# A change to a kernel

A Trainium2 kernel in Tile for eight cores. Each change is traced through the code before it is run; then its result is given, and at the end why.

## The inputs

From the reference program:

~~~python
D_MODEL = 2048
BATCH = 1
SEQ = 256
DEPTH = 1
D_FF = 5632
A_HEADS = 8
A_HEAD_DIM = 128
Q_LORA = 512
KV_LORA = 256
IDX_HEADS = 16
IDX_DIM = 128
TOPK_MAX = 256
Q_BLOCK = 128
B_HEADS = 8
B_HEAD_DIM = 128
CONV_WIDTH = 4
CHUNK = 64
B_WIDTH = B_HEADS * B_HEAD_DIM
D_MIX = A_HEADS * A_HEAD_DIM + B_WIDTH
IN_SPLITS = (Q_LORA, KV_LORA, IDX_DIM, IDX_HEADS, B_WIDTH, B_WIDTH, B_WIDTH, B_WIDTH, B_HEADS, B_HEADS)
D_IN = sum(IN_SPLITS)
DEEPNORM_ALPHA = (2.0 * DEPTH) ** 0.25
DEEPNORM_BETA = (8.0 * DEPTH) ** -0.25
EPS = 1e-6
kernel_name = 'hybrid_dsa_gdn_macaron_block'
~~~

The reference program's inputs, by name, type and shape, before any split over the cores:

~~~text
x: bfloat16 [1, 256, 2048]
ffn1_w_gate: bfloat16 [1, 2048, 5632]
ffn1_w_up: bfloat16 [1, 2048, 5632]
ffn1_w_down: bfloat16 [1, 5632, 2048]
ln1_g: bfloat16 [1, 2048]
ln1_b: bfloat16 [1, 2048]
w_in: bfloat16 [1, 2048, 5024]
q_norm_g: bfloat16 [1, 512]
kv_norm_g: bfloat16 [1, 256]
w_uq: bfloat16 [1, 512, 8, 128]
w_uk: bfloat16 [1, 8, 128, 256]
w_uv: bfloat16 [1, 8, 256, 128]
w_q_idx: bfloat16 [1, 512, 2048]
k_idx_ln_g: bfloat16 [1, 128]
k_idx_ln_b: bfloat16 [1, 128]
conv_w: bfloat16 [1, 4, 3072]
a_log: bfloat16 [1, 8]
dt_bias: bfloat16 [1, 8]
o_norm_g: bfloat16 [1, 128]
w_out: bfloat16 [1, 2048, 2048]
ln2_g: bfloat16 [1, 2048]
ln2_b: bfloat16 [1, 2048]
ffn2_w_gate: bfloat16 [1, 2048, 5632]
ffn2_w_up: bfloat16 [1, 2048, 5632]
ffn2_w_down: bfloat16 [1, 5632, 2048]
ln3_g: bfloat16 [1, 2048]
ln3_b: bfloat16 [1, 2048]
~~~

## The kernel

This version passes the check below. Parts that the changes do not touch are left out, as marked.

~~~python
from concourse import mybir
import concourse.bass as bass
A8 = ("core_a", "core_b", "hbm")
BF = mybir.dt.bfloat16
F32 = mybir.dt.float32
I32 = mybir.dt.int32
ALU = mybir.AluOpType
ACTF = mybir.ActivationFunctionType
AX = mybir.AxisListType
GROUPS = [list(range(8))]
ALPHA = 2.0 ** 0.25
EPS = 1e-6
NEG = -1.0e30
MARK = -3.0e38
def input_shard_spec():
    return {
        "ffn1_w_gate": (None, None, A8),
        "ffn1_w_up": (None, None, A8),
        "ffn1_w_down": (None, A8, None),
        "ffn2_w_gate": (None, None, A8),
        "ffn2_w_up": (None, None, A8),
        "ffn2_w_down": (None, A8, None),
        "a_log": (None, A8),
        "dt_bias": (None, A8),
        "w_out": (None, None, A8),
    }
def kernel(tc, ins, outs):
    nc = tc.nc
    V, S, P, T, Q = nc.vector, nc.scalar, nc.gpsimd, nc.tensor, nc.sync
# ... lines 30 to 36 left out
    ):
        def psA(shape, dt=F32, name="psa"):
            return pp.tile(shape, dt, name=name, tag="A", bufs=3)
        def psG(shape, dt=F32, name="psg"):
            return pp.tile(shape, dt, name=name, tag="G", bufs=3)
        def psB(shape, dt=F32, name="psb"):
            return pp.tile(shape, dt, name=name, tag="B", bufs=2)
        class Arena:
            def __init__(self):
                self.at = 0
                self.off = {}
            def tile(self, shape, dt, name, at=None, tag=None):
                n = 1
                for v in shape[1:]:
                    n *= v
                n = (n * (2 if dt == BF else 4) + 31) // 32 * 32
                if at is None:
                    o = self.at
                    self.at += n
                else:
                    o = at if isinstance(at, int) else self.off[at]
                self.off[name] = o
                return ar.tile(shape, dt, name=name, tag=name, offset=o)
        ap = Arena()
        hhs = [ap.tile([128, 6, 2, 256], BF, "hh1"), None]
        zzs = [ap.tile([128, 2, 4, 2, 64], F32, "zz1"), None, None]
        hT = ap.tile([128, 2, 8, 16, 16], BF, "hT")
        h1 = ap.tile([128, 16, 32], F32, "h1")
        h2 = ap.tile([128, 16, 32], F32, "h2")
        kva = ap.tile([128, 8, 3, 32], F32, name="kva")
        oaa = ap.tile([128, 8, 256], BF, name="oaa")
        oba = ap.tile([128, 8, 256], BF, name="oba")
        md = ap.tile([128, 8, 64], F32, name="md")
        gab = ap.tile([128, 8, 32], F32, name="gab")
        STAGE = ap.at
        class Comm:
            def __init__(self, *outs):
                self.cm = tc.collective(replica_groups=GROUPS, shared_outs=list(outs), sems=len(outs))
                self.cc = self.cm.__enter__()
                self.sems = list(self.cc.sems)
            def _go(self, dst, src, **kw):
                r = self.sems.pop(0)
                inc = self.cc.remote_dma_broadcast_einops(dst, src, remote_sem=r, **kw)
                self.cc.wait_inc(r, inc, acquire=[dst])
                if not self.sems:
                    self.cm.__exit__(None, None, None)
            def a2a(self, dst, src):
                self._go(dst, src, rearrange="R p S f -> S p R f")
            def allgather(self, dst, src):
                self._go(dst, src, repeat="R p f -> S p R f")
        SYNC = mybir.DependencyInfo(mybir.DependencyClass.Sync, mybir.DependencyReason.DATA)
        NOSYNC = mybir.DependencyInfo(mybir.DependencyClass.NoSync, mybir.DependencyReason.DATA)
        inflight = []
        def load(depth=2, after=None, **kw):
            d = Q.dma_start(**kw)
            if after is not None:
                tc.add_manual_dep(d.ins, after.ins.name, SYNC, reason="load gate")
            if depth and len(inflight) >= depth:
                tc.add_manual_dep(d.ins, inflight[-depth].ins.name, SYNC, reason="load depth")
            inflight.append(d)
            return d
        wz = cp.tile([128, 512], BF, name="wz")
        P.memset(wz[:], 0.0)
        def warm(n, ps_new=None):
            pz_ = (ps_new or psG)([128, 512], name="wps")
            for _ in range(n):
                tc.keep_in_program_order(T.matmul(pz_[:], wz[:, 0:128], wz[:], start=True, stop=True))
        pid_q = Q.partition_id()
        pid_v = V.partition_id()
        xtok = ap.tile([128, 2, 2048], BF, name="xtok")
# ... lines 107 to 110 left out
        def ffn_weights(pref, dup, depth):
            wx = r1.tile([128, 16, 768], BF, name=pref + "wx", tag=pref + "wx", offset=0)
            wy = [r1.tile([128, 4, 640], BF, name=f"{pref}wy{c}", tag=f"{pref}wy{c}", offset=24576 + 5120 * c) for c in range(4)]
            wd = r1.tile([128, 6, 2048], BF, name=pref + "wd", tag=pref + "wd", offset=46080)
            sg, su = [ins[pref + n][0].rearrange("(k p) f -> p k f", p=128) for n in ("_w_gate", "_w_up")]
            def ld_x(kc, part, k0=0, k1=4, gate=None):
                ks = slice(kc * 4 + k0, kc * 4 + k1)
                if part:
                    load(depth, gate, out=wx[:, ks, 448:768], in_=su[:, ks, 384:704])
                else:
                    load(depth, gate, out=wx[:, ks, 0:448], in_=sg[:, ks, 0:448])
            def ld_y(kc, part, k0=0, k1=4, gate=None):
                ks = slice(kc * 4 + k0, kc * 4 + k1)
                if part:
                    load(depth, gate, out=wy[kc][:, k0:k1, 0:256], in_=sg[:, ks, 448:704])
                else:
                    load(depth, gate, out=wy[kc][:, k0:k1, 256:640], in_=su[:, ks, 0:384])
            dsrc = ins[pref + "_w_down"][0]
            def ld_d(c, gate=None):
                cs = slice(c * 512, (c + 1) * 512)
                load(depth, gate, out=wd[:, 0:3, cs], in_=dsrc[0:384, cs].rearrange("(k p) f -> p k f", p=128))
                load(depth, gate, out=wd[:, 3:5, cs], in_=dsrc[448:704, cs].rearrange("(k p) f -> p k f", p=128))
                load(depth, gate, out=wd[0:64, 5, cs], in_=dsrc[384:448, cs])
                if True:
                    load(depth, gate, out=wd[64:128, 5, cs], in_=dsrc[384:448, cs])
# ... lines 136 to 154 left out
                def load_y(kc, gate):
                    ld_y(kc, 0, gate=gate)
                    ld_y(kc, 1, gate=gate)
                return wx, wy, wd, lambda gate: [ld_d(c, gate) for c in q4], load_y
            return wx, wy, wd
        wuk = wp.tile([128, 8, 256], BF, name="wuk")
# ... lines 161 to 163 left out
        dxi = ap.tile([128, 128], I32, name="dxi")
        P.iota(dxi[:], pattern=[[1, 128]], base=0, channel_multiplier=-1)
        dx = ap.tile([128, 128], F32, name="dx")
        V.tensor_copy(dx[:], dxi[:])
        idf = cp.tile([128, 128], F32, name="idf")
        V.tensor_scalar(idf[:], dx[:], 0.0, None, ALU.is_equal)
        idb = cp.tile([128, 128], BF, name="idb")
        V.tensor_copy(idb[:], idf[:])
        warm(5)
        xT = ap.tile([128, 16, 256], BF, name="xT")
        xo = ap.tile([128, 16, 32], BF, name="xo")
# ... lines 175 to 181 left out
        vec = ap.tile([128, 128], BF, name="vec")
# ... lines 183 to 195 left out
        alog = cp.tile([128, 1], BF, name="alog")
        S.dma_start(out=alog[:], in_=ins["a_log"][:, :].to_broadcast([128, 1]))
        dtb = cp.tile([128, 1], BF, name="dtb")
        S.dma_start(out=dtb[:], in_=ins["dt_bias"][:, :].to_broadcast([128, 1]))
        ixi = ap.tile([128, 128], I32, name="ixi")
        P.iota(ixi[:], pattern=[[1, 128]], base=0, channel_multiplier=0)
        ipi = ap.tile([128, 128], I32, name="ipi")
        P.iota(ipi[:], pattern=[[0, 128]], base=0, channel_multiplier=1)
        xri = ap.tile([128, 128], I32, name="xri")
        V.tensor_tensor(xri[:], ixi[:], ipi[:], ALU.bitwise_xor)
        xr = ap.tile([128, 128], F32, name="xr")
        V.tensor_copy(xr[:], xri[:])
        ones_ln = cp.tile([128, 128], F32, name="ones_ln")
        P.memset(ones_ln[:], 1.0 / 2048)
        ones_lb = cp.tile([128, 128], BF, name="ones_lb")
        P.memset(ones_lb[:], 1.0 / 2048)
        ones_f = cp.tile([128, 128], F32, name="ones_f")
        P.memset(ones_f[:], 1.0)
        ones_b = cp.tile([128, 128], BF, name="ones_b")
        P.memset(ones_b[:], 1.0)
        ones_o = cp.tile([128, 128], BF, name="ones_o")
        P.memset(ones_o[:], 1.0 / 128)
        epsc = cp.tile([128, 1], F32, name="epsc")
        P.memset(epsc[:], EPS)
        epsc4 = cp.tile([128, 1], F32, name="epsc4")
        P.memset(epsc4[:], 4 * EPS)
        onec = ones_f[:, 0:1]
        same = cp.tile([128, 128], F32, name="same")
        V.tensor_scalar(same[:], xr[:], 64.0, None, ALU.is_lt)
        tri = cp.tile([128, 128], F32, name="tri")
        V.scalar_tensor_tensor(tri[:], dx[:], 0.0, same[:], ALU.is_ge, ALU.mult)
        trl = ap.tile([128, 128], F32, name="trl")
        V.scalar_tensor_tensor(trl[:], dx[:], 0.0, same[:], ALU.is_le, ALU.mult)
        mT = cp.tile([128, 128], F32, name="mT")
        V.tensor_scalar(mT[:], tri[:], -NEG, NEG, ALU.mult, ALU.add)
        mL = cp.tile([128, 128], F32, name="mL")
        V.tensor_scalar(mL[:], trl[:], NEG, -NEG, ALU.mult, ALU.add)
        MT = ap.tile([128, 128], F32, name="MT")
        V.scalar_tensor_tensor(MT[:], dx[:], 0.0, xr[:], ALU.is_gt, ALU.mult)
        lev = cp.tile([128, 6, 128], BF, name="lev")
        geb = ap.tile([128, 7, 128], BF, name="geb")
# ... lines 237 to 240 left out
        m1 = cp.tile([128, 128], F32, name="m1")
        V.tensor_scalar(m1[:], xr[:], 1.0, None, ALU.is_equal)
        V.scalar_tensor_tensor(m1[:], dx[:], 0.0, m1[:], ALU.is_lt, ALU.mult)
        rep = cp.tile([128, 128], F32, name="rep")
        repi = ap.tile([128, 128], I32, name="repi")
# ... lines 246 to 248 left out
        wti = ap.tile([128, 480], I32, name="wti")
        P.iota(wti[:], pattern=[[0, 480]], base=0, channel_multiplier=1)
        V.tensor_scalar(wti[:], wti[:], 31, None, ALU.bitwise_and)
        wtu = ap.tile([128, 480], I32, name="wtu")
        P.iota(wtu[:], pattern=[[-1, 480]], base=224, channel_multiplier=0)
        wtf = ap.tile([128, 480], F32, name="wtf")
        V.tensor_tensor(wtf[:], wti[:], wtu[:], ALU.add)
        dist = ap.tile([128, 256], F32, name="dist")
        V.tensor_copy(dist[:], wtf[:, bass.ds(pid_v * (-32) + 224, 256)])
        nsl = cp.tile([128, 2], F32, name="nsl")
        for h in range(8):
            P.memset(nsl[(h % 4) * 32:(h % 4) * 32 + 32, h // 4:h // 4 + 1], -(2.0 ** -(h + 1)))
        cm = cp.tile([128, 256], F32, name="cm")
        V.tensor_scalar(cm[:], dist[:], 0.0, NEG, ALU.is_lt, ALU.mult)
        biasA = cp.tile([128, 2, 256], F32, name="biasA")
        for g in range(2):
            V.scalar_tensor_tensor(biasA[:, g, :], dist[:], nsl[:, g:g + 1], cm[:], ALU.mult, ALU.add)
        nidf = cp.tile([128, 128], F32, name="nidf")
        V.tensor_scalar(nidf[:], idf[:], -1.0, None, ALU.mult)
        vT = cp.tile([128, 128], F32, name="vT")
        diag = cp.tile([128, 12, 128], BF, name="diag")
        dtf = cp.tile([128, 1], F32, name="dtf")
        nexpa = cp.tile([128, 1], F32, name="nexpa")
        def late_consts():
            pv = psB([128, 128], BF, name="pv")
            T.transpose(pv[:], vec[:], idb[:])
            V.tensor_copy(vT[:], pv[:])
            for i in range(12):
                P.tensor_scalar(diag[:, i, :], idb[:], vT[:, CONV0 + i:CONV0 + i + 1], None, ALU.mult)
            tc.keep_in_program_order(S.activation(nexpa[:], alog[:], ACTF.Exp))
            V.tensor_scalar(nexpa[:], nexpa[:], -1.0, None, ALU.mult)
            V.tensor_copy(dtf[:], dtb[:])
        def vcol(nm):
            r, n = vrow[nm]
            return vT[:, r:r + n]
        V.tensor_copy(xo[:], xT[:, :, bass.ds(pid_v * 32, 32)])
        startup.__exit__(None, None, None)
        def tables():
            tc.keep_in_program_order(S.preload_act_table_set("natural_log_exp_and_others"))
        def ffn(w, rhs, hl, send, fold, ks=tuple(range(16)), perm=(0, 1, 2, 3)):
            wx, wy, wd = w
            hh = hhs[0] if hl else ap.tile([128, 6, 2, 256], BF, "hh2", at="hh1")
            if not hl:
                P.memset(hh[64:128, 5, 0, :], 0.0)
            def group_mm(js, ps_new):
                pss = [ps_new([128, 2, 256], name="gu") for _ in js]
                for k in ks:
                    for j, ps in zip(js, pss):
                        if j == 5:
                            T.matmul(ps[:, 0, :], wx[:, k, 384:512], rhs(k), start=(k == ks[0]), stop=(k == ks[-1]))
                            continue
                        if j < 3:
                            wg_, wu_ = wx[:, k, j * 128:(j + 1) * 128], wy[k // 4][:, k % 4, 256 + j * 128:384 + j * 128]
                        else:
                            wg_, wu_ = wy[k // 4][:, k % 4, (j - 3) * 128:(j - 2) * 128], wx[:, k, 512 + (j - 3) * 128:640 + (j - 3) * 128]
                        T.matmul(ps[:, 0, :], wg_, rhs(k), start=(k == ks[0]), stop=False, skip_group_check=True)
                        T.matmul(ps[:, 1, :], wu_, rhs(k), start=False, stop=(k == ks[-1]), skip_group_check=True)
                return pss
            def hidden(j, ps):
                n = 128 if j < 5 else 64
                sg = rot.tile([128, 256], F32, name="sg", bufs=2)
                S.activation(sg[0:n], ps[0:n, 0, :], ACTF.Silu)
                up = ps[:, 1, :] if j < 5 else ps[64:128, 0, :]
                if hl:
                    h = rot.tile([128, 256], F32, name="hf", bufs=2)
# ... lines 314 to 330 left out
            for i, (hf, c, q0, q1) in enumerate(UNITS):
# ... lines 332 to 336 left out
                    def tok(n, j, l):
                        return hh[0:n, j, l, :].rearrange("p (r h t) -> p h r t", h=2, t=16)[:, hf]
# ... lines 339 to 351 left out
                for n, batch in enumerate(batches):
                    for j, out, l, r, first in batch:
                        T.matmul(out, l, r, start=(j == 0 and first), stop=(j == 5), skip_group_check=True)
                    if n == 0 and i == 1:
                        continue
                    u = n - 1 if i == 1 else i
                    send(u, units[u][0])
                    for _ in range({3: 1, 4: 2, 5: 1, 6: 1}.get(i, 0)):
                        pending.pop(0)()
                    pending += [fold(v) for v in ((6, 7, 8) if u == 8 else (u,) if u < 6 else ())]
            return pending, dn_order
        UNITS = ((0, 0, 0, 4), (0, 1, 0, 4), (0, 2, 0, 4), (0, 3, 0, 4), (1, 0, 0, 4), (1, 1, 0, 4), (1, 2, 0, 4), (1, 3, 0, 2), (1, 3, 2, 4))
        def square(i, o, z):
            if i < 7:
                V.tensor_tensor(o, z, z, ALU.mult)
            else:
                S.activation(o, z, ACTF.Square)
        def ln_chunk(zz, i, psts):
            hf, c, q0, q1 = UNITS[i]
            qs = slice(q0 * 16, q1 * 16)
            square(i, zz[:, hf, c, 1, qs], zz[:, hf, c, 0, qs])
            return lambda: T.matmul(psts[hf][:, :, qs], ones_ln[:], zz[:, hf, c, :, qs], start=(c == 0), stop=(c == 3 and q1 == 4), skip_group_check=True)
        def ln_chunk_b(zz, i, psts):
            hf, c, q0, q1 = UNITS[i]
            qs = slice(q0 * 16, q1 * 16)
            zb = rot.tile([128, 2, 64], BF, name="zb", bufs=4)
            square(i, zb[:, 1, qs], zz[:, hf, c, 0, qs])
            V.tensor_copy(zb[:, 0, qs], zz[:, hf, c, 0, qs])
            def go():
                for q in range(q0, q1):
                    T.matmul(psts[hf][:], ones_lb[:], zb[:, :, q * 16:(q + 1) * 16], start=(c == 0 and q == 0), stop=(c == 3 and q == 3))
            return go
        def ln_finish(zz, pst, g, b, epst, dests, wide=False, nt=16, split=1):
            st = rot.tile([128, 2, 32], F32, name="st")[:, :, 0:nt]
            if wide:
                sti = V.tensor_reduce(st, pst[:].rearrange("p a (q t) -> p a t q", q=4), AX.X, ALU.add)
            else:
                sti = V.tensor_copy(st, pst[:])
            tc.keep_in_program_order(sti)
            mu = st[:, 0, :]
            var = rot.tile([128, 32], F32, name="var")[:, 0:nt]
            V.tensor_tensor(var, mu, mu, ALU.mult)
            V.tensor_tensor(var, st[:, 1, :], var, ALU.subtract)
            rs = rot.tile([128, 32], F32, name="rs")[:, 0:nt]
            tc.keep_in_program_order(S.activation(rs, var, ACTF.Ln, bias=epst[:]))
            tc.keep_in_program_order(S.activation(rs, rs, ACTF.Exp, scale=-0.5))
            u = rot.tile([128, 512], F32, name="zg", bufs=1)[:, 0:16 * nt].rearrange("p (c q t) -> p c q t", c=4, q=4)
            zc = zz[:, :, 0, :].rearrange("p c (q t) -> p c q t", q=4)
            def vec_(v, q0, q1, c0, c1):
                return v.rearrange("p (c q) -> p c q", q=4)[:, c0:c1, q0:q1].unsqueeze(3).to_broadcast([128, c1 - c0, q1 - q0, nt])
            def tok(v, q0, q1, c0, c1):
                return v.unsqueeze(1).unsqueeze(1).to_broadcast([128, c1 - c0, q1 - q0, nt])
            order = tc.manual_schedule(engines={mybir.EngineType.DVE, mybir.EngineType.Pool})
            order.__enter__()
            for q0, q1, out, then in dests:
                for eng, c0, c1 in ((P, 0, split), (V, split, 4))[0 if split else 1:]:
                    a = (q0, q1, c0, c1)
                    uu = u[:, c0:c1, q0:q1, :]
                    eng.tensor_tensor(uu, zc[:, c0:c1, q0:q1, :], tok(mu, *a), ALU.subtract)
                    eng.tensor_tensor(uu, uu, vec_(g, *a), ALU.mult)
                    eng.tensor_tensor(uu, uu, tok(rs, *a), ALU.mult)
                    if isinstance(out, list):
                        for h_, o_ in enumerate(out):
                            qq = slice(h_ * 2, h_ * 2 + 2)
                            eng.tensor_tensor(o_[:, c0:c1], uu[:, :, qq], vec_(b, *a)[:, :, qq], ALU.add)
                    else:
                        eng.tensor_tensor(out[:, c0:c1], uu, vec_(b, *a), ALU.add)
                then()
            order.__exit__(None, None, None)
            return u
        def ln_full(h, u, b):
            hp = h.rearrange("p (c a b) t -> p c a b t", a=2, b=2)
            up = u.rearrange("p c (b a) t -> p c a b t", a=2)
            bp = b.rearrange("p (c b a) -> p c a b", a=2, b=2)
            for a in range(2):
                r = V.tensor_tensor(hp[:, :, a], up[:, :, a], bp[:, :, a].unsqueeze(3).to_broadcast([128, 4, 2, 32]), ALU.add)
            return r
        zz1 = zzs[0]
        last_evict = [None]
        def chunk_bufs(dt, srcs, dsts, pre):
            ss, dd = [], []
            for i, (hf, c, q0, q1) in enumerate(UNITS):
                ss.append(ap.tile([128, 8, q1 - q0, 16], dt, f"{pre}s{i}", at=srcs[i]))
                dd.append(ap.tile([128, 8, (q1 - q0) * 16], dt, f"{pre}d{i}", at=dsts[i]))
            return ss, dd
        def emitter(cm, ss, dd, zz, res, psts, stats, pe_from=9):
            def send(i, ps):
                src, dst = ss[i], dd[i]
                hf, c, q0, q1 = UNITS[i]
                ev = tc.keep_in_program_order(S.copy(src[:].rearrange("p s k t -> p k s t"), ps[:].rearrange("p k (s t) -> p k s t", s=8)))
                last_evict[0] = ev
                cm.a2a(dst[:], src[:].rearrange("p s k t -> p s (k t)"))
            def fold(i):
                dst = dd[i]
                hf, c, q0, q1 = UNITS[i]
                n = (q1 - q0) * 16
                if pe_from <= i:
                    red = psA([128, 64], name="redp")
                    for r in range(8):
                        T.matmul(red[:, 0:n], idb[:], dst[:, r, :], start=(r == 0), stop=(r == 7))
                else:
                    red = rot.tile([128, 64], F32, name="red")
                    V.tensor_reduce(red[:, 0:n], dst[:].rearrange("p r f -> p f r"), AX.X, ALU.add)
                V.scalar_tensor_tensor(zz[:, hf, c, 0, q0 * 16:q1 * 16].rearrange("p (k t) -> p k t", t=16),
                                       res[:, c * 4 + q0:c * 4 + q1, hf * 16:hf * 16 + 16], 2.0 * ALPHA,
                                       red[:, 0:n].rearrange("p (k t) -> p k t", t=16), ALU.mult, ALU.add)
                return stats(zz, i, psts)
# ... lines 459 to 466 left out
        h1hl = ap.tile([128, 2, 2, 16, 16], BF, name="h1hl", at=STAGE)
        def ln1(hf):
            u1 = ln_finish(zz1[:, hf], psts1[hf], vcol("ln1_g"), vcol("ln1_b"), epsc4,
                           [(0, 4, h1hl[:, hf, 0].rearrange("p (c q) t -> p c q t", q=4),
                             lambda: cm1.allgather(hT[:, hf].rearrange("p r k t -> p r (k t)"), h1hl[:, hf, 0].rearrange("p k t -> p (k t)")))], wide=True, split=hf)
            for eng, k0, k1 in ((P, 0, 5), (V, 5, 16)) if hf else ((V, 0, 16),):
                kk = slice(k0, k1)
                hh_ = h1[:, kk, hf * 16:hf * 16 + 16]
                eng.tensor_tensor(hh_, u1.rearrange("p c q t -> p (c q) t")[:, kk], vcol("ln1_b")[:, kk].unsqueeze(2).to_broadcast([128, k1 - k0, 16]), ALU.add)
                g = eng.tensor_tensor(h1hl[:, hf, 1, kk], hh_, h1hl[:, hf, 0, kk], ALU.subtract)
            return g
        def fold1a(i):
            go = fold1(i)
            if i != 3:
                return go
            def last():
                go()
                ln1(0)
            return last
        left, pe_order = ffn(f1, lambda k: xT[:, k, :], True, send1, fold1a)
        win = ins["w_in"][0]
        wlat = r1.tile([128, 16, 928], BF, name="wlat", offset=0)
# ... lines 489 to 491 left out
        wgdn = [r1.tile([128, 16, 128], BF, name=f"wgdn{i}", offset=29696 + 4096 * i) for i in range(4)]
        load(in_=win[:, 5008:5024].rearrange("(k p) f -> p k f", p=128), out=wlat[:, :, 912:928])
        SLOT = (2, 0, 1, 3)
        def load_gdn(i, **kw):
            for kc in range(2):
                load(out=wgdn[SLOT[i]][:, kc * 8:(kc + 1) * 8],
                     in_=win[kc * 1024:(kc + 1) * 1024, bass.ds(pid_q * 128 + (912 + 1024 * i), 128)].rearrange("(k p) f -> p k f", p=128), **kw)
        load_gdn(1)
        load_gdn(2, after=last_evict[0])
        wqi = r1.tile([128, 4, 2048], BF, name="wqi", offset=46080)
        def load_qi(k, gate):
            load(out=wqi[:, :, k * 512:(k + 1) * 512], in_=ins["w_q_idx"][0][:, k * 512:(k + 1) * 512].rearrange("(k p) f -> p k f", p=128), after=gate)
        load_qi(0, last_evict[0])
        ap.at = STAGE + 2048
        pl7 = psA([32, 2, 2, 16], name="pl7")
        pl = psA([128, 7, 2, 2, 16], name="pl")
        def latents7(hf):
            for k in range(16):
                T.matmul(pl7[:, hf], wlat[:, k, 896:928], h1hl[:, hf, :, k, :], start=(k == 0), stop=(k == 15))
        def latents(hf, j0=0, j1=7):
            for j in range(j0, j1):
                for k in range(16):
                    T.matmul(pl[:, j, hf], wlat[:, k, j * 128:j * 128 + 128], h1hl[:, hf, :, k, :], start=(k == 0), stop=(k == 15))
        pgs = [psG([128, 256], name="pg") for _ in range(2)]
        def project_half(i, hf):
            pv_ = pgs[i - 1][:].rearrange("p (r h t) -> p h r t", h=2, t=16)[:, hf]
            for k in range(16):
                T.matmul(pv_, wgdn[SLOT[i]][:, k, :], hT[:, hf, :, k, :], start=(k == 0), stop=(k == 15))
# ... lines 520 to 525 left out
        latents(0, 4, 7)
        project_half(1, 0)
        gate = ln1(1)
        project_half(2, 0)
        latents7(1)
        latents(1)
        lhi = rot.tile([128, 8, 32], F32, name="lhi", tag="tmp2k", bufs=2)
        lat = ap.tile([128, 7, 32], F32, name="lat")
        lat7 = ap.tile([32, 32], F32, name="lat7")
        def fold(o, l, p):
            lv = l.rearrange("p j (h t) -> p j h t", t=16)
            S.copy(lv, p[:, :, :, 1, :])
            return V.tensor_tensor(o.rearrange("p j (h t) -> p j h t", t=16), p[:, :, :, 0, :], lv, ALU.add)
        gate7 = fold(lat7[:].unsqueeze(1), lhi[0:32, 7:8, :], pl7[:].unsqueeze(1))
        cm1.allgather(gab[0:32], lat7[:])
        cm2 = Comm(kva[:].rearrange("p r j t -> p r (j t)"), oaa[:], oba[:], md[:])
        for k in range(1, 4):
            load_qi(k, gate)
        wuv = wp.tile([128, 8, 2, 128], BF, name="wuv")
        def load_uv(kc):
            load(out=wuv[:, kc * 4:(kc + 1) * 4], in_=ins["w_uv"][0][kc * 4:(kc + 1) * 4].rearrange("h (j p) d -> p h j d", p=128))
        load_uv(0)
        fold(lat[:], lhi[:, 0:7, :], pl[:])
        cq = ap.tile([128, 4, 32], F32, name="cq")
        V.tensor_tensor(cq[:], lat[:, 0:4, :], vcol("q_norm_g").unsqueeze(2).to_broadcast([128, 4, 32]), ALU.mult)
        cuhl = ap.tile([128, 4, 2, 32], BF, name="cuhl")
        cqhl = ap.tile([128, 4, 2, 32], BF, name="cqhl")
        def split_q(o):
            V.tensor_copy(o[:, :, 0, :], cq[:])
            V.tensor_tensor(o[:, :, 1, :], cq[:], o[:, :, 0, :], ALU.subtract)
        split_q(cuhl)
        sq = ap.tile([128, 8, 32], F32, name="sq")
        S.activation(sq[:, 0:7, :], lat[:, 0:7, :], ACTF.Square)
        V.tensor_copy(sq[:, 7, :], lat[:, 6, :])
        sel = ap.tile([32, 2], F32, name="sel")
        for i in range(2):
            w = V.tensor_copy(sel[:, i:i + 1], idf[0:32, bass.ds(pid_v + (16 + 8 * i), 1)])
            tc.add_manual_dep(w.ins, gate.ins.name, NOSYNC, reason="after ln1")
        def sigm(e, x):
            S.activation(e, x, ACTF.Exp, scale=-1.0)
            S.activation(e, e, ACTF.Ln, bias=onec)
            S.activation(e, e, ACTF.Exp, scale=-1.0)
        xpad = ap.tile([128, 3, 260], BF, name="xpad")
        P.memset(xpad[:, :, 0:3], 0.0)
        ee = ap.tile([128, 4, 256], F32, name="ee", at="hh1")
        qk = ap.tile([128, 2, 256], F32, name="qk", at=ap.off["hh1"] + 4096)
        sqk = ap.tile([128, 2, 256], BF, name="sqk")
        rn = ap.tile([128, 2, 256], F32, name="rn", at="zz1")
        qkn = ap.tile([128, 2, 256], BF, name="qkn")
        vv = ap.tile([128, 256], BF, name="vv")
        qn, kn = qkn[:, 0, :], qkn[:, 1, :]
        PARTS = ((3, 7, 11, 15), (11, 15), (7, 15), (3, 7, 11, 15))
        def project_parts(i):
            pg = psB([128, 256], name="pgp")
            for k in range(16):
                T.matmul(pg[:], wgdn[SLOT[i]][:, k, :], hT[:, :, :, k, :].rearrange("p h r t -> p r h t"), start=(k == 0), stop=(k == 15))
                if k in PARTS[i]:
                    yield pg
        def conv_in(s, pg):
            S.copy(xpad[:, s, 3:259], pg[:])
        def conv(s):
            pc = psB([128, 256], name="pc")
            for w in range(4):
                T.matmul(pc[:], diag[:, s * 4 + w, :], xpad[:, s, w:w + 256], start=(w == 0), stop=(w == 3))
            sigm(ee[:, s, :], pc[:])
            o = qk[:, s, :] if s < 2 else vv[:]
            V.tensor_tensor(o, ee[:, s, :], pc[:], ALU.mult)
        def l2n(s):
            S.activation(sqk[:, s, :], qk[:, s, :], ACTF.Square)
            pq_ = psG([128, 256], name="pss")
            T.matmul(pq_[:], ones_b[:], sqk[:, s, :], start=True, stop=True)
            S.activation(rn[:, s, :], pq_[:], ACTF.Ln, bias=epsc[:])
            S.activation(rn[:, s, :], rn[:, s, :], ACTF.Exp, scale=-0.5)
            V.scalar_tensor_tensor(qkn[:, s, :], qk[:, s, :], 128.0 ** -0.5 if s == 0 else 1.0, rn[:, s, :], ALU.mult, ALU.mult)
# ... lines 600 to 605 left out
        kvx = ap.tile([128, 3, 32], F32, name="kvx")
        lst = ap.tile([128, 4, 32], F32, name="lst")
        sm = ap.tile([128, 2, 32], F32, name="sm")
# ... lines 609 to 624 left out
        wuq = r1.tile([128, 4, 1024], BF, name="wuq", offset=46080 + 16384)
# ... lines 626 to 630 left out
        wout = wp.tile([128, 16, 256], BF, name="wout")
        for kc in range(2):
            load(out=wout[:, kc * 8:(kc + 1) * 8], in_=ins["w_out"][0][kc * 1024:(kc + 1) * 1024].rearrange("(k p) f -> p k f", p=128))
        cm2.allgather(kva[:].rearrange("p r j t -> p r (j t)"), kvx[:].rearrange("p j t -> p (j t)"))
        conv_in(1, pgs[0])
        qi = ap.tile([128, 16, 32], F32, name="qi", at=ap.off["zz1"] + 2048)
        tmpq = rot.tile([128, 16, 32], F32, name="tmpq", tag="tmp2k", bufs=2)
        def q_half(half):
            pq = psA([128, 8, 64], name="pq")
            for hh_ in range(8):
                h = half * 8 + hh_
                for k in range(4):
                    T.matmul(pq[:, hh_, :], wqi[:, k, h * 128:(h + 1) * 128], cuhl[:, k, :, :], start=(k == 0), stop=(k == 3))
            hs = slice(half * 8, half * 8 + 8)
            S.copy(tmpq[:, hs, :], pq[:, :, 32:64])
            V.tensor_tensor(qi[:, hs, :], pq[:, :, 0:32], tmpq[:, hs, :], ALU.add)
        q_half(0)
        q_half(1)
        pw = psA([32, 16], name="pw")
        lat7w = ap.tile([16, 32], F32, name="lat7w")
        V.tensor_tensor(lat7w[:], lat7[0:16, :], lst[0:16, 0, :], ALU.mult)
        T.transpose(pw[:], lat7w[:], idf[0:16, 0:16])
        wtk = ap.tile([32, 16], F32, name="wtk")
        V.tensor_copy(wtk[:], pw[:])
        gx = ap.tile([128, 2], F32, name="gx")
        V.tensor_scalar(gx[:], pgt[:, :, 0], dtf[:], None, ALU.add)
        ga = ap.tile([128, 2, 2], F32, name="ga")
        V.tensor_scalar(ga[:, 1, :], pgt[:, :, 1], -80.0, None, ALU.max)
        tc.keep_in_program_order(S.activation(ga[:, 0, :], gx[:], ACTF.Abs))
        S.activation(ga[:], ga[:], ACTF.Exp, scale=-1.0)
        S.activation(ga[:], ga[:], ACTF.Ln, bias=onec)
        gg = ap.tile([128, 2], F32, name="gg")
        V.scalar_tensor_tensor(gg[:], gx[:], 0.0, ga[:, 0, :], ALU.max, ALU.add)
        V.tensor_scalar(gg[:], gg[:], nexpa[:], None, ALU.mult)
        bt = ap.tile([128, 2], F32, name="bt")
        S.activation(bt[:], ga[:, 1, :], ACTF.Exp, scale=-1.0)
        gB = ap.tile([128, 2, 2, 128], F32, name="gB")
        V.tensor_copy(gB[:, 0], gg[:].unsqueeze(2).to_broadcast([128, 2, 128]))
        V.tensor_copy(gB[:, 1], ga[:, 1, :].unsqueeze(2).to_broadcast([128, 2, 128]))
        project_half(2, 1)
# ... lines 671 to 675 left out
        gc = ap.tile([128, 2, 2], F32, name="gc")
        V.tensor_copy(gc[:], pgc[:])
        ksc = ap.tile([128, 2, 2], F32, name="ksc")
        gcb = ap.tile([128, 2, 2], F32, name="gcb")
        V.tensor_tensor(gcb[:, 0, :], gc[:, 0, :], ga[:, 1, :], ALU.subtract)
        V.tensor_tensor(gcb[:, 1, :], gc[:, 1, :], gc[:, 0, :], ALU.subtract)
        S.activation(ksc[:], gcb[:], ACTF.Exp)
        pw2 = psA([128, 16], name="pw2")
        T.matmul(pw2[:], rep[0:32, :], wtk[:], start=True, stop=True)
        wcol = ap.tile([128, 4], F32, name="wcol")
        for hh_ in range(4):
            V.tensor_copy(wcol[hh_ * 32:hh_ * 32 + 32, :], pw2[hh_ * 32:hh_ * 32 + 32, :].rearrange("p (g h) -> p g h", h=4)[:, :, hh_])
        selw = ap.tile([128, 4, 128], F32, name="selw")
        for g in range(4):
            V.tensor_scalar(selw[:, g, :], rep[:], wcol[:, g:g + 1], None, ALU.mult)
        rl = ap.tile([128, 4, 256], F32, name="rl")
        pis = []
        def idx(g):
            if g % 2 == 0:
                pis.append(psA([128, 2, 256], name="pi"))
            T.matmul(pis[-1][:, g % 2, :], qi[:, g * 4:(g + 1) * 4, :], kva[:, :, 2, :], start=True, stop=True)
            if g % 2 == 1:
                S.activation(rl[:, g - 1:g + 1, :], pis[-1][:], ACTF.Relu)
# ... lines 699 to 708 left out
        eg = ap.tile([128, 2, 128], F32, name="eg")
        S.activation(eg[:], pgr[:], ACTF.Exp)
        uT = ap.tile([128, 3, 2, 128], F32, name="uT")
# ... lines 712 to 715 left out
        DT = ap.tile([128, 2, 2, 128], F32, name="DT")
        S.activation(DT[:], uT[:, 0:2], ACTF.Exp)
        DL = ap.tile([128, 2, 128], F32, name="DL")
# ... lines 719 to 726 left out
        sc = ap.tile([128, 256], F32, name="sc")
        att = ap.tile([128, 2, 256], F32, name="att")
        kvb = ap.tile([128, 2, 256], BF, name="kvb", at="h1hl")
        for j in range(2):
            P.tensor_copy(kvb[:, j, :].rearrange("p (r t) -> p r t", r=8), kva[:, :, j, :])
        def score(g):
            T.matmul(psc[:], selw[:, g, :], rl[:, g, :], start=(g == 0), stop=(g == 3))
            if g == 3:
                V.tensor_tensor(sc[:], psc[:], cm[:], ALU.add)
        def logit(g):
            pa = psA([128, 256], name="pa")
            for r in range(2):
                T.matmul(pa[:], ql[:, r, g * 4:(g + 1) * 4, :], kva[:, :, r, :], start=(r == 0), stop=(r == 1))
                if r == 0:
                    yield
            V.scalar_tensor_tensor(att[:, g, :], pa[:], -(128.0 ** -0.5), biasA[:, g, :], ALU.mult, ALU.subtract)
            yield
# ... lines 744 to 747 left out
        kvt = ap.tile([128, 2, 256], BF, name="kvt")
# ... lines 749 to 753 left out
        AT = ap.tile([128, 2, 128], BF, name="AT")
# ... lines 755 to 757 left out
        ATl = ap.tile([128, 6, 2, 128], BF, name="ATl", at="uT")
        for b in range(6):
            (V if b == 0 else P).tensor_tensor(ATl[:, b], AT[:], lev[:, b, :].unsqueeze(1).to_broadcast([128, 2, 128]), ALU.mult)
        XX = ap.tile([128, 2, 2, 128], BF, name="XX")
# ... lines 762 to 764 left out
        def level_y(b, XX):
            pY = psG([128, 2, 128], name="pY")
            for i in range(2):
                T.matmul(pY[:, i, :], ATl[:, b, i, :], XX[:, 0, i, :], start=True, stop=True)
            Y = rot.tile([128, 2, 128], BF, name="Y")
            S.activation(Y[:], pY[:], ACTF.Copy, scale=-1.0)
            pZ = psG([128, 2, 2, 128], name="pZ")
            T.matmul(pZ[:], idb[:], XX[:], start=True, stop=False, skip_group_check=True)
            return Y, pZ
        def level_z(b, XX, YZ):
# ... lines 775 to 780 left out
            Xn = rot.tile([128, 2, 2, 128], BF, name="Xn")
# ... lines 782 to 787 left out
        qf = ap.tile([128, 8, 32], F32, name="qf")
        tq2 = rot.tile([128, 8, 32], F32, name="tq2", tag="tmp2k", bufs=2)
        qhl = ap.tile([128, 8, 2, 32], BF, name="qhl")
        def uq_half(half):
            pq = psA([128, 4, 64], name="pq")
            for hh_ in range(4):
                h = half * 4 + hh_
                for k in range(4):
                    T.matmul(pq[:, hh_, :], wuq[:, k, h * 128:(h + 1) * 128], cqhl[:, k, :, :], start=(k == 0), stop=(k == 3))
            hs = slice(half * 4, half * 4 + 4)
            S.copy(tq2[:, hs], pq[:, :, 32:64])
            V.tensor_tensor(qf[:, hs], pq[:, :, 0:32], tq2[:, hs], ALU.add)
            V.tensor_copy(qhl[:, hs, 0, :], qf[:, hs])
            V.tensor_tensor(qhl[:, hs, 1, :], qf[:, hs], qhl[:, hs, 0, :], ALU.subtract)
        ql = ap.tile([128, 2, 8, 32], F32, name="ql")
        tql = rot.tile([128, 2, 8, 32], F32, name="tql", tag="tmp2k", bufs=2)
        def uk_half(r):
            pq = psA([128, 8, 64], name="pq")
            for h in range(8):
                T.matmul(pq[:, h, :], wuk[:, h, r * 128:(r + 1) * 128], qhl[:, h, :, :], start=True, stop=True)
            S.copy(tql[:, r], pq[:, :, 32:64])
            V.tensor_tensor(ql[:, r], pq[:, :, 0:32], tql[:, r], ALU.add)
        kbe = ap.tile([128, 2, 128], BF, name="kbe")
        kd = ap.tile([128, 2, 128], BF, name="kd")
        vb = ap.tile([128, 2, 128], BF, name="vb")
        def tok(src):
            ptk = psG([128, 2, 128], BF, name="ptk")
            for i in range(2):
                T.transpose(ptk[:, i, :], src[:, i * 128:(i + 1) * 128], idb[:])
            return ptk
        def tok_out(ptk, outs):
            t = rot.tile([128, 2, 128], BF, name="tokc")
            S.copy(t[:], ptk[:])
            for o, sc_ in outs:
                for i in range(2):
                    P.tensor_scalar(o[:, i, :], t[:, i, :], sc_[:, i:i + 1], None, ALU.mult)
# ... lines 824 to 829 left out
        XX = level_z(1, XX, yz)
        uq_half(0)
        m8 = ap.tile([128, 8], F32, name="m8")
# ... lines 833 to 837 left out
        XX = level_z(2, XX, yz)
# ... lines 839 to 841 left out
        XX = level_z(3, XX, yz)
# ... lines 843 to 847 left out
        XX = level_z(4, XX, yz)
# ... lines 849 to 851 left out
        XX = level_z(5, XX, yz)
# ... lines 853 to 859 left out
        kcd = ap.tile([128, 2, 128], BF, name="kcd")
# ... lines 861 to 864 left out
        val = ap.tile([128, 2, 128], F32, name="val")
        vn = ap.tile([128, 2, 128], BF, name="vn")
        S.copy(vn[0:64, 0, :], pval[0:64, 0, :])
        S.copy(val[:], pval[:])
        Sb = [None] + [ap.tile([128, 128], BF, name=f"Sb{n}") for n in range(1, 4)]
        def chunk_rows(n):
            return n // 2, slice(64 * (n % 2), 64 * (n % 2) + 64)
        def state(n):
            i, rr = chunk_rows(n)
            pS = psG([128, 128], name="pS")
            T.matmul(pS[:], kd[rr, i, :], vn[rr, i, :], start=True, stop=True)
            if n == 0:
                V.tensor_copy(Sb[1][:], pS[:])
                return
            cd = eg[:, i, rr.stop - 1:rr.stop]
            V.scalar_tensor_tensor(Sb[n + 1][:], Sb[n][:], cd, pS[:], ALU.mult, ALU.add)
        def newv(n):
            i, rr = chunk_rows(n)
            pv_ = psG([128, 128], name="pvn")
            T.matmul(pv_[rr, :], kcd[:, i, rr], Sb[n][:], start=True, stop=True)
            V.tensor_tensor(vn[rr, i, :], val[rr, i, :], pv_[rr, :], ALU.subtract)
        nmx = ap.tile([128, 2], F32, name="nmx")
        pe = ap.tile([128, 2, 256], F32, name="pe", at="qi")
        ssum = ap.tile([128, 2], F32, name="ssum")
        pb = ap.tile([128, 2, 256], BF, name="pb")
        def rowmax(g):
            V.tensor_tensor_reduce(out=att[:, g, :], in0=att[:, g, :], in1=sc[:], scale=1.0, scalar=3.0e38,
                                   op0=ALU.add, op1=ALU.min, accum_out=nmx[:, g:g + 1])
        def expo(g):
            S.activation(pe[:, g, :], att[:, g, :], ACTF.Exp, bias=nmx[:, g:g + 1], scale=-1.0, accum_out=ssum[:, g:g + 1])
        def normal(g):
            V.reciprocal(ssum[:, g:g + 1], ssum[:, g:g + 1])
            V.tensor_scalar(pb[:, g, :], pe[:, g, :], ssum[:, g:g + 1], None, ALU.mult)
# ... lines 898 to 925 left out
        pTs = ap.tile([128, 2, 256], BF, name="pTs", at="qhl")
# ... lines 927 to 937 left out
        ol = ap.tile([128, 2, 256], BF, name="ol", at="qf")
# ... lines 939 to 944 left out
        ai = ap.tile([128, 2, 128], BF, name="ai")
        V.tensor_tensor(ai[:], pai[:], DT[:, 0], ALU.mult)
        qd = ap.tile([128, 256], BF, name="qd")
# ... lines 948 to 953 left out
        oa = ap.tile([128, 256], BF, name="oa")
# ... lines 955 to 964 left out
        so = ap.tile([128, 256], BF, name="so")
# ... lines 966 to 969 left out
        sz = ap.tile([128, 256], F32, name="sz")
        V.scalar_tensor_tensor(sz[:], ee[:, 3, :], vcol("o_norm_g"), pz[:], ALU.mult, ALU.mult)
        V.tensor_tensor(sz[:], poT[:], sz[:], ALU.mult)
        ro = ap.tile([128, 256], F32, name="ro")
        S.activation(ro[:], pso[:], ACTF.Ln, bias=epsc[:])
        S.activation(ro[:], ro[:], ACTF.Exp, scale=-0.5)
        ob = ap.tile([128, 256], BF, name="ob")
# ... lines 977 to 981 left out
        cm2.allgather(oaa[:], oa[:])
        cm2.allgather(oba[:], ob[:])
        load_y(1, gateo)
        load_y(2, gateo)
        hT2 = ap.tile([128, 2, 8, 8, 32], BF, name="hT2", at="hT")
        at_s = [STAGE + 8192 + 1024 * i for i in range(8)] + [STAGE + 8192 + 7680]
        rst, rsu = chunk_bufs(BF, at_s, [o + 8192 for o in at_s], "rt")
        oall = ap.tile([128, 2, 8, 256], BF, name="oall", at=STAGE + 24576)
        pm = [psB([128, 256], name=f"pm{j}") for j in range(2)]
        oav = oaa[:].rearrange("p r (h t) -> p r h t", h=8)
        for j in range(2):
            for k in range(8):
                T.matmul(pm[j][:], wout[:, k, j * 128:(j + 1) * 128], oav[:, :, k, :], start=(k == 0), stop=False)
        for j in range(2):
            for k in range(8):
                T.matmul(pm[j][:], wout[:, 8 + k, j * 128:(j + 1) * 128], oba[:, k, :], start=False, stop=(k == 7))
        ms = ap.tile([128, 8, 2, 32], F32, name="ms", at=STAGE + 2048)
        for j in range(2):
            gatem = (S.copy, V.tensor_copy)[j](ms[:, :, j, :], pm[j][:].rearrange("p (s t) -> p s t", s=8))
        cm2.a2a(md[:], ms[:].rearrange("p s j t -> p s (j t)"))
        cm3 = Comm(*[hT2[:, h].rearrange("p r k t -> p r (k t)") for h in range(2)], *[t[:] for t in rsu], oall[:, 0], oall[:, 1])
        zz2 = ap.tile([128, 4, 2, 128], F32, name="zz2", at="zz1")
        pst2 = psA([128, 2, 32], name="pst")
        warm(8)
        zb2 = ap.tile([128, 2, 512], BF, name="zb2", at=STAGE + 4096)
        for h in range(2):
            hs = slice(h * 256, h * 256 + 256)
            zh = zz2[:, h * 2:h * 2 + 2, 0, :]
            gatez = V.scalar_tensor_tensor(zh, h1[:, h * 8:h * 8 + 8, :].rearrange("p (c k) t -> p c (k t)", c=2), ALPHA,
                                   md[:, h * 4:h * 4 + 4, :].rearrange("p (c a) f -> p c (a f)", c=2), ALU.mult, ALU.add)
            S.activation(zb2[:, 1, hs].rearrange("p (c f) -> p c f", c=2), zh, ACTF.Square)
            V.tensor_copy(zb2[:, 0, hs].rearrange("p (c f) -> p c f", c=2), zh)
            for k in range(h * 8, h * 8 + 8):
                T.matmul(pst2[:], ones_lb[:], zb2[:, :, k * 32:(k + 1) * 32], start=(k == 0), stop=(k == 15))
        h2b = ap.tile([128, 2, 8, 32], BF, name="h2b", at=STAGE)
        warm(14)
        def send2(h):
            return lambda: cm3.allgather(hT2[:, h].rearrange("p r k t -> p r (k t)"), h2b[:, h].rearrange("p k t -> p (k t)"))
        u2 = ln_finish(zz2, pst2, vcol("ln2_g"), vcol("ln2_b"), epsc,
                       [(h * 2, h * 2 + 2, h2b[:, h].rearrange("p (c q) t -> p c q t", q=2), send2(h)) for h in range(2)], nt=32)
        gate = ln_full(h2[:], u2, vcol("ln2_b"))
        load_y(3, gate)
        load_d(gate)
        tc.keep_in_program_order(S.preload_act_table_set("silu_and_others"))
        zz3 = ap.tile([128, 2, 4, 2, 64], F32, name="zz3", at="zz1")
        psts3 = [psA([128, 2, 16], name=f"pst3{h}") for h in range(2)]
        send3, fold3 = emitter(cm3, rst, rsu, zz3, h2, psts3, ln_chunk_b, 6)
        order2 = [c * 4 + h * 2 + q for h in range(2) for c in range(4) for q in range(2)]
        gp3 = ap.tile([128, 2, 16], F32, name="gp3", at=STAGE + 6144)
        for n, nm in enumerate(("ln3_g", "ln3_b")):
            V.tensor_copy(gp3[:, n].rearrange("p (c a b) -> p c a b", a=2, b=2), vcol(nm).rearrange("p (c b a) -> p c a b", a=2, b=2))
        h3 = ap.tile([128, 2, 2, 16, 4, 2], BF, name="h3", at=STAGE + 4096)
        ot = ap.tile([128, 2, 256], BF, name="ot", at=STAGE + 5120)
        o = outs[0][0].rearrange("(r h t) (c f) -> h (t c) r f", h=2, t=16, f=256)
        def ln3(hf):
            ln_finish(zz3[:, hf], psts3[hf], gp3[:, 0], gp3[:, 1], epsc4, [(0, 4, [h3[:, hf, a].rearrange("p t c b -> p c b t") for a in range(2)], lambda: None)], split=2 - hf)
        def finish(hf):
            pf = psB([128, 2, 128], BF, name="pf")
            for c in range(4):
                for q in range(2):
                    T.transpose(pf[c * 32:(c + 1) * 32, q, :], h3[:, hf, q, c * 4:c * 4 + 4].rearrange("p t c b -> p (t c b)"), idb[:])
            (V.tensor_copy if hf else S.copy)(ot[:, hf], pf[:].rearrange("p a f -> p (a f)"))
            cm3.allgather(oall[:, hf], ot[:, hf])
            for c in range(2):
                (Q, S if hf else Q)[c].dma_start(out=o[hf][:, c * 4:c * 4 + 4], in_=oall[:, hf, c * 4:c * 4 + 4, :])
        def fold3a(i):
            go = fold3(i)
            if i != 3:
                return go
            def last():
                go()
                ln3(0)
            return last
        left, dn_order = ffn(f2, lambda k: hT2[:, (k % 4) // 2, :, k // 4 * 2 + k % 2, :], False, send3, fold3a, order2, (0, 2, 1, 3))
        finish(0)
        for go in left:
            go()
        ln3(1)
        finish(1)
        dn_order.__exit__(None, None, None)
~~~

## The check

Each version is built for the chip and then run in the instruction-level simulator with its race detector on. The run must end, and the outputs must be finite and agree with the reference within bounds. A version can fail by a data race, a semaphore race, a deadlock, NaN or inf, wrong values, a read of memory that it has not written, or a refusal by the build. The simulator fills memory that was never written with NaN and refuses most reads of bytes that still belong to an earlier tile. Tile gives a tile its slot at its first write; tiles of one tag take their slots in the order in which the code first writes them, while other ready work may be reordered; a deadlock over slots is found when the kernel is built.

## Change 1, to the kernel above

~~~diff
--- before.py
+++ after.py
@@ -66,7 +66,7 @@
         kva = ap.tile([128, 8, 3, 32], F32, name="kva")
         oaa = ap.tile([128, 8, 256], BF, name="oaa")
         oba = ap.tile([128, 8, 256], BF, name="oba")
-        md = ap.tile([128, 8, 64], F32, name="md")
+        mds = [ap.tile([128, 8, 32], F32, name=f"md{j}") for j in range(2)]
         gab = ap.tile([128, 8, 32], F32, name="gab")
         STAGE = ap.at
         class Comm:
@@ -285,7 +285,7 @@
         startup.__exit__(None, None, None)
         def tables():
             tc.keep_in_program_order(S.preload_act_table_set("natural_log_exp_and_others"))
-        def ffn(w, rhs, hl, send, fold, ks=tuple(range(16)), perm=(0, 1, 2, 3)):
+        def ffn(w, rhs, hl, send, fold, ks=tuple(range(16)), perm=(0, 1, 2, 3), pops={3: 1, 4: 2, 5: 1, 6: 1}, mid=None):
             wx, wy, wd = w
             hh = hhs[0] if hl else ap.tile([128, 6, 2, 256], BF, "hh2", at="hh1")
             if not hl:
@@ -356,9 +356,13 @@
                         continue
                     u = n - 1 if i == 1 else i
                     send(u, units[u][0])
-                    for _ in range({3: 1, 4: 2, 5: 1, 6: 1}.get(i, 0)):
+                    for _ in range(pops.get(i, 0)):
                         pending.pop(0)()
-                    pending += [fold(v) for v in ((6, 7, 8) if u == 8 else (u,) if u < 6 else ())]
+                    if mid and u == 8:
+                        mid()
+                    for v in (6, 7, 8) if u == 8 else (u,) if u < 6 else ():
+                        go = fold(v)
+                        pending += go if isinstance(go, list) else [go]
             return pending, dn_order
         UNITS = ((0, 0, 0, 4), (0, 1, 0, 4), (0, 2, 0, 4), (0, 3, 0, 4), (1, 0, 0, 4), (1, 1, 0, 4), (1, 2, 0, 4), (1, 3, 0, 2), (1, 3, 2, 4))
         def square(i, o, z):
@@ -383,15 +387,16 @@
             return go
         def ln_finish(zz, pst, g, b, epst, dests, wide=False, nt=16, split=1):
             st = rot.tile([128, 2, 32], F32, name="st")[:, :, 0:nt]
-            if wide:
-                sti = V.tensor_reduce(st, pst[:].rearrange("p a (q t) -> p a t q", q=4), AX.X, ALU.add)
-            else:
-                sti = V.tensor_copy(st, pst[:])
-            tc.keep_in_program_order(sti)
             mu = st[:, 0, :]
             var = rot.tile([128, 32], F32, name="var")[:, 0:nt]
-            V.tensor_tensor(var, mu, mu, ALU.mult)
-            V.tensor_tensor(var, st[:, 1, :], var, ALU.subtract)
+            if wide:
+                tc.keep_in_program_order(V.tensor_reduce(st, pst[:].rearrange("p a (q t) -> p a t q", q=4), AX.X, ALU.add))
+                V.tensor_tensor(var, mu, mu, ALU.mult)
+                V.tensor_tensor(var, st[:, 1, :], var, ALU.subtract)
+            else:
+                tc.keep_in_program_order(V.tensor_copy(mu, pst[:, 0, :]))
+                tc.keep_in_program_order(V.scalar_tensor_tensor(var, mu, -1.0, mu, ALU.mult, ALU.mult))
+                tc.keep_in_program_order(V.tensor_tensor(var, pst[:, 1, :], var, ALU.add))
             rs = rot.tile([128, 32], F32, name="rs")[:, 0:nt]
             tc.keep_in_program_order(S.activation(rs, var, ACTF.Ln, bias=epst[:]))
             tc.keep_in_program_order(S.activation(rs, rs, ACTF.Exp, scale=-0.5))
@@ -538,7 +543,7 @@
             return V.tensor_tensor(o.rearrange("p j (h t) -> p j h t", t=16), p[:, :, :, 0, :], lv, ALU.add)
         gate7 = fold(lat7[:].unsqueeze(1), lhi[0:32, 7:8, :], pl7[:].unsqueeze(1))
         cm1.allgather(gab[0:32], lat7[:])
-        cm2 = Comm(kva[:].rearrange("p r j t -> p r (j t)"), oaa[:], oba[:], md[:])
+        cm2 = Comm(kva[:].rearrange("p r j t -> p r (j t)"), oaa[:], oba[:], *[t[:] for t in mds])
         for k in range(1, 4):
             load_qi(k, gate)
         wuv = wp.tile([128, 8, 2, 128], BF, name="wuv")
@@ -646,6 +651,7 @@
             V.tensor_tensor(qi[:, hs, :], pq[:, :, 0:32], tmpq[:, hs, :], ALU.add)
         q_half(0)
         q_half(1)
+        project_half(2, 1)
         pw = psA([32, 16], name="pw")
         lat7w = ap.tile([16, 32], F32, name="lat7w")
         V.tensor_tensor(lat7w[:], lat7[0:16, :], lst[0:16, 0, :], ALU.mult)
@@ -667,7 +673,6 @@
         gB = ap.tile([128, 2, 2, 128], F32, name="gB")
         V.tensor_copy(gB[:, 0], gg[:].unsqueeze(2).to_broadcast([128, 2, 128]))
         V.tensor_copy(gB[:, 1], ga[:, 1, :].unsqueeze(2).to_broadcast([128, 2, 128]))
-        project_half(2, 1)
         conv_in(2, pgs[1])
         conv(1)
         pgc = psG([128, 2, 2], name="pgc")
@@ -995,23 +1000,23 @@
         for j in range(2):
             for k in range(8):
                 T.matmul(pm[j][:], wout[:, 8 + k, j * 128:(j + 1) * 128], oba[:, k, :], start=False, stop=(k == 7))
-        ms = ap.tile([128, 8, 2, 32], F32, name="ms", at=STAGE + 2048)
+        ms = ap.tile([128, 2, 8, 32], F32, name="ms", at=STAGE + 2048)
         for j in range(2):
-            gatem = (S.copy, V.tensor_copy)[j](ms[:, :, j, :], pm[j][:].rearrange("p (s t) -> p s t", s=8))
-        cm2.a2a(md[:], ms[:].rearrange("p s j t -> p s (j t)"))
+            gatem = (S.copy, V.tensor_copy)[j](ms[:, j], pm[j][:].rearrange("p (s t) -> p s t", s=8))
+            cm2.a2a(mds[j][:], ms[:, j])
         cm3 = Comm(*[hT2[:, h].rearrange("p r k t -> p r (k t)") for h in range(2)], *[t[:] for t in rsu], oall[:, 0], oall[:, 1])
         zz2 = ap.tile([128, 4, 2, 128], F32, name="zz2", at="zz1")
         pst2 = psA([128, 2, 32], name="pst")
         warm(8)
         zb2 = ap.tile([128, 2, 512], BF, name="zb2", at=STAGE + 4096)
         for h in range(2):
-            hs = slice(h * 256, h * 256 + 256)
-            zh = zz2[:, h * 2:h * 2 + 2, 0, :]
-            gatez = V.scalar_tensor_tensor(zh, h1[:, h * 8:h * 8 + 8, :].rearrange("p (c k) t -> p c (k t)", c=2), ALPHA,
-                                   md[:, h * 4:h * 4 + 4, :].rearrange("p (c a) f -> p c (a f)", c=2), ALU.mult, ALU.add)
-            S.activation(zb2[:, 1, hs].rearrange("p (c f) -> p c f", c=2), zh, ACTF.Square)
-            V.tensor_copy(zb2[:, 0, hs].rearrange("p (c f) -> p c f", c=2), zh)
-            for k in range(h * 8, h * 8 + 8):
+            zh = zz2[:, :, 0, :].rearrange("p c (a j t) -> p j c a t", a=2, j=2)[:, h]
+            zo = zb2[:].rearrange("p n (c a j t) -> p n j c a t", c=4, a=2, j=2)[:, :, h]
+            V.scalar_tensor_tensor(zh, h1[:].rearrange("p (c a j) t -> p j c a t", a=2, j=2)[:, h], ALPHA,
+                                   mds[h][:].rearrange("p (c a) t -> p c a t", a=2), ALU.mult, ALU.add)
+            S.activation(zo[:, 1], zh, ACTF.Square)
+            V.tensor_copy(zo[:, 0], zh)
+            for k in range(h, 16, 2):
                 T.matmul(pst2[:], ones_lb[:], zb2[:, :, k * 32:(k + 1) * 32], start=(k == 0), stop=(k == 15))
         h2b = ap.tile([128, 2, 8, 32], BF, name="h2b", at=STAGE)
         warm(14)
@@ -1046,14 +1051,9 @@
                 (Q, S if hf else Q)[c].dma_start(out=o[hf][:, c * 4:c * 4 + 4], in_=oall[:, hf, c * 4:c * 4 + 4, :])
         def fold3a(i):
             go = fold3(i)
-            if i != 3:
-                return go
-            def last():
-                go()
-                ln3(0)
-            return last
-        left, dn_order = ffn(f2, lambda k: hT2[:, (k % 4) // 2, :, k // 4 * 2 + k % 2, :], False, send3, fold3a, order2, (0, 2, 1, 3))
-        finish(0)
+            return [go, lambda: ln3(0)] if i == 3 else go
+        left, dn_order = ffn(f2, lambda k: hT2[:, (k % 4) // 2, :, k // 4 * 2 + k % 2, :], False, send3, fold3a, order2, (0, 2, 1, 3),
+                             {3: 1, 4: 2, 5: 1, 6: 2}, lambda: finish(0))
         for go in left:
             go()
         ln3(1)
~~~

### Trace

1. The diff in order.
 - `md` (one [128,8,64] F32 tile) becomes `mds`, two [128,8,32] F32 tiles.
 - `ffn` gains `pops` and `mid`; `fold` may return a list of closures.
 - `ln_finish`, non-wide branch: copies the mean only, and the variance reads `pst[:, 1, :]` in PSUM directly.
 - `cm2` has five outputs and five semaphores in place of four.
 - `project_half(2, 1)` moves ahead of `pw` (PSUM `pgs[1]`, tag G).
 - `ms` becomes [128,2,8,32], sent as two `a2a` calls.
 - The `zz2`/`zb2` loop splits by `j` instead of by rank half; `gatez` goes.
 - `fold3a` returns `[go, ln3(0)]`; `finish(0)` moves into `mid`.

2. Arena space. Old `md` is 8*64*4 = 2048 bytes. Each new tile is 8*32*4 = 1024 bytes, a multiple of 32, so the pair takes 2048. `gab` and `STAGE` keep their offsets. The names `md0`, `md1` are explicit, so they take distinct slots. Printed readers of `md[` are all replaced.

3. Does `cm2` hand out the right semaphores? `sems=len(outs)` is 5. The pops are `kva`, `oaa`, `oba`, then `mds[0]` and `mds[1]`. The list empties on the fifth, so `__exit__` runs after the last send and before `cm3 = Comm(...)`. Each output has its own semaphore, so no increment of one transfer can satisfy the other's wait.

4. Are the two sends well formed? `ms[:, j]` is [128,8,32]; the source `pm[j]` is [128,256] viewed as s=8, t=32. `a2a(mds[j][:], ms[:, j])` matches "R p S f -> S p R f" with f=32. `ms` still fills `STAGE+2048` to `STAGE+4096`; `zb2` starts at `STAGE+4096` and `h2b` ends at `STAGE+1024`, so neither overlaps. For j=1, `V.tensor_copy` writes the second 1024 bytes while the first is being sent: disjoint bytes. The send of each half follows its own copy through tile tracking. Could a fast peer's write into `md1` hit bytes in use? That storage has no printed earlier reader or writer. No hazard appears.

5. Do the new views select the same features? Earlier, rank R's pair j sat at `md[:, R, j*32+t]`, flattened to k = 2R+j. Now R = (c a), and `h1` uses "(c a j)", so k = 4c+2a+j = 2R+j. First trip h=0: even k. R=0 gives k=0 and R=7 gives k=14. Second trip h=1: k=1 to 15. In `zz2[:, :, 0, :]` the 128 columns are (a j t), so k=5 is c=1, a=0, j=1 at column 32, as before. `zb2` columns are (c a j t): k=5 lies at 160, equal to `k*32`. Values agree, and every `zz2` mean-plane byte is written once over both trips.

6. Are these operands legal? `zh` has free dims [4,2,32] with steps 256, 64, 1: three free dims and a partition dim. The Trainium skill's Vector operand page names three-3-D-pattern layouts for two-tensor forms, and its SBUF page describes a 4-D tensor layout; `ln_finish` uses three free dims on this engine as well. `h1` and `mds` views collapse further. `zo[:, 1]` drops n and matches `zh` in shape, so `Square` and the copy have matching operands. All start at partition 0, so the two Vector inputs share a quadrant.

7. Accumulation of `pst2`. Trip h=0 issues k=0,2,...,14 with `start` at 0; h=1 issues 1,3,...,15 with `stop` at 15. That is one start, first, and one stop, last, over 16 terms on one bank. `warm(14)` and `warm(8)` use tag G, other banks. Each matmul reads columns already written in its trip. No group is reopened.

8. `ln_finish`. `mu` = E[z]; `scalar_tensor_tensor(var, mu, -1.0, mu, mult, mult)` gives -mu²; adding `pst[:, 1, :]` gives E[z²]-mu². Only one operand of that add is in PSUM, which satisfies the limit of one PSUM tensor input on VectorE. Shapes are [128,32] for ln2 and [128,16] for ln3. `st[:, 1, :]` is no longer written; is it read? Only `mu` is used later, so the unwritten half is never read. The wide branch is unchanged arithmetic. The kept Vector order follows data flow, so it adds no cycle.

9. `project_half(2, 1)` early. It reads `wgdn[1]`, loaded by `load_gdn(2, ...)`, and `hT[:, 1]`, gathered inside `ln1(1)`; both are emitted earlier and neither depends on `pw` or the `ga` chain. `pgs[1]` stays allocated until `conv_in(2, pgs[1])`. Its `start` on k=0 clears bits in the bank but leaves the data of half 0, which `project_half(2, 0)` finished. Its neighbours `q_half(1)` and `pw` use tag A. The wait only moves.

10. Pending list in the second `ffn`. The batch construction is left out; the printed `u` rule has units 0 and 1 sent at i=1. After i=2: g0,g1,g2. i=3 pops g0, adds g3 and L (`ln3(0)`). i=4 pops g1,g2, adds g4: [g3,L,g4]. i=5 pops g3, adds g5: [L,g4,g5]. i=6 pops two: L, g4. At i=8 `mid()` runs with [g5]; then g6, g7, g8 join. The list never underruns. L follows g3, which carries the `stop` for half 0, so `psts3[0]` is complete. The first `ffn` keeps the default dictionary and non-list closures.

11. Does `finish(0)` read `h3` early, or upset `cm3`? L is traced at i=6, before the transposes at i=8. `send(8)` precedes `mid()`, so the `cm3` order stays hT2 twice, nine `rsu`, then `oall[:, 0]`; `oall[:, 1]` still comes last and closes it.

12. Could the earlier transposes block? They need h3 from `ln3(0)`, whose inputs are g3 and earlier Vector work, none of it needing g5 or folds 6 to 8. `pf` takes a tag B slot after earlier tiles whose copies precede it in the code. `redp` for 6 to 8 takes free tag A slots beside `psts3[1]`, each released by its own `scalar_tensor_tensor`. The kept ScalarE order is send(6), Ln, Exp, send(7), send(8); Ln waits on g3's result and earlier Vector work. Across ranks, every core sends in the same order. No cycle is found.

13. Removed names: `gatez` has no printed reader after its loop, and those lines are printed in full. `gatem` is still assigned and gates nothing printed.

14. Weighing. No fault was found. The riskiest new access is the strided split of `zz2`/`zb2` fed by `mds[h]`; it is closed by k = 4c+2a+j matching `k * 32` in the matmul loop. Second is `finish(0)` ahead of folds 6 to 8, closed by `{3: 1, 4: 2, 5: 1, 6: 2}` running L at i=6. The forecast is a pass, with residual doubt in the hidden parts of `ffn`.

Verdict before the run: it passes the check (chance of passing: 83 in 100).

### Result

The version was refused by the build.

~~~text
AssertionError: scalar_tensor_tensor: out lowers to [[1024, 128], [256, 4], [64, 2], [1, 32]], which has 3 free dimensions of more than one element; the compiler back end takes at most two besides the partition dimension (contiguous dimensions merge: slice or rearrange the operand so that they do, or issue one scalar_tensor_tensor per outer index) (the compiler back end: "ScalarTensorTensor instruction requires 2D or 3D inputs")
~~~

## Trying a fix

The build refuses the output of a `scalar_tensor_tensor`: three free dimensions where two are the limit. Step 6 took them as legal. The numbers belong to `zh`: `zz2` has 1024 elements per partition, c steps 256 (4), a steps 64 (2), t steps 1 (32). Choosing one j leaves a gap of 32 columns after each run, so neither c with a nor a with t merges. The line `zh = zz2[:, :, 0, :].rearrange(...)` set it off. `h1` steps 128 and 64 and `mds[h]` 64 and 32 over c and a, so those merge. The repair must give each instruction two free dimensions and keep the split by j. Issuing one per `a` does so without moving `zz2`. `Square` and the copy are other instructions; `send` already gives `S.copy` three free dimensions, and the `gp3` lines give `V.tensor_copy` three.

~~~diff
--- before.py
+++ after.py
@@ -1013,6 +1013,7 @@
             zh = zz2[:, :, 0, :].rearrange("p c (a j t) -> p j c a t", a=2, j=2)[:, h]
             zo = zb2[:].rearrange("p n (c a j t) -> p n j c a t", c=4, a=2, j=2)[:, :, h]
-            V.scalar_tensor_tensor(zh, h1[:].rearrange("p (c a j) t -> p j c a t", a=2, j=2)[:, h], ALPHA,
-                                   mds[h][:].rearrange("p (c a) t -> p c a t", a=2), ALU.mult, ALU.add)
+            for a_ in range(2):
+                V.scalar_tensor_tensor(zh[:, :, a_], h1[:].rearrange("p (c a j) t -> p j c a t", a=2, j=2)[:, h, :, a_], ALPHA,
+                                       mds[h][:].rearrange("p (c a) t -> p c a t", a=2)[:, :, a_], ALU.mult, ALU.add)
             S.activation(zo[:, 1], zh, ACTF.Square)
             V.tensor_copy(zo[:, 0], zh)
~~~

Each half now has free dimensions c (4) and t (32) in all three operands, with output steps 256 and 1, inside the limit of two. The two writes cover the same bytes as before, and `Square` and the copy follow them through `zz2`. The patch adds two Vector instructions and no storage. What remains is a fault that the refusal hid: a limit on the three-dimensional input of `Square`, or the moved `finish(0)`. The sends and the pending list count out, so a pass is likelier. Chance of passing: 82 in 100.

The patched version passed the check.

The run confirms that splitting the write by `a_` clears the refusal and that the rest of the change passes; the patched version was not run on a chip. The patch cures the fault for the check and keeps the split by `j`; it gives up one instruction per half for two. The try's "so neither c with a nor a with t merges" is half right: the gap parts only a from t.

## Why change 1 failed

The deciding rule comes from the message: the compiler back end takes at most two free dimensions of more than one element for this instruction, counted after contiguous dimensions merge.

Two separate breaks keep the output apart. Fixing `j` leaves a hole between the runs of `t`. The second plane of `zz2` lies between consecutive `c`; without it the c step would be 2*64 = 128 and c would merge with a.

Before the change these lines were protected by their slice, `zh = zz2[:, h * 2:h * 2 + 2, 0, :]`. It took whole rows of 128 columns, so only c and one contiguous run remained.

On a chip. The build refuses this version, so no program exists and nothing reaches a chip.

The trace in hindsight. Step 6 went wrong. It computed the right steps, "256, 64, 1: three free dims and a partition dim", and then passed them. It supported this with "a 4-D tensor layout" and with `ln_finish` using three free dims. Those `ln_finish` lines are `tensor_tensor`, a different instruction. The Trainium skill's page on DVE scalar operands describes `s3s3d3_tt` as three 3-D patterns with no immediate, while this `scalar_tensor_tensor` takes the immediate `ALPHA`, so that layout could not support the pass.

Step 14 named this access as the riskiest but closed it by the feature index k alone, which says nothing about how many dimensions the operand has.

The printed code held a hint: each printed `scalar_tensor_tensor` output of the kernel before the change, such as `qkn[:, s, :]` or the fold's `"p (k t) -> p k t"`, reduces to at most two free dimensions. Step 6's remark that the `h1` and `mds` views collapse further is right; the output does not.

Steps 5 and 7 hold: the patched version keeps their feature map and accumulation order, and passes.

To carry over. When a change re-slices an operand of `scalar_tensor_tensor`, write out each operand's [step, count] list, merge contiguous dimensions, and check that at most two free dimensions of more than one element remain. A three-free-dim `tensor_tensor` elsewhere does not show that this instruction takes them.
